# A change to a kernel

A Trainium2 kernel in Tile for eight cores. Each change is traced through the code before it is run; then its result is given, and at the end why.

## The inputs

From the reference program:

~~~python
D_MODEL = 1024
BATCH = 1
SEQ = 2048
DEPTH = 1
CHUNK = 64
POOL_WIDTH = D_MODEL // 2
POOL_WINDOWS = (2, 4, 8, 16)
N_POOL_GROUPS = len(POOL_WINDOWS)
POOL_GROUP = POOL_WIDTH // N_POOL_GROUPS
SB_WIDTH = D_MODEL - POOL_WIDTH
SB_HEAD_DIM = 64
SB_HEADS = SB_WIDTH // SB_HEAD_DIM
Q_BLOCK = 128
D_FF = 4 * D_MODEL
PLE_DIM = 256
IN_WIDTH = POOL_WIDTH + 3 * SB_WIDTH
EPS = 1e-6
kernel_name = "hybrid_pool_stickbreaking_block"
_drawn_inputs = setup_float32
def setup_float32(seed: int = 0) -> dict:
    key = jax.random.key(0)
    ks = jax.random.split(key, 20)
    f32 = jnp.float32
    def nrm(k, shape, fan_in):
        return jax.random.normal(k, shape, f32) * (fan_in ** -0.5)
    def gain(k, shape):
        return 1.0 + 0.05 * jax.random.normal(k, shape, f32)
    return {
        "x": jax.random.normal(ks[0], (BATCH, SEQ, D_MODEL), f32),
        "p": jax.random.normal(ks[1], (DEPTH, BATCH, SEQ, PLE_DIM), f32),
        "g_mix_pre": gain(ks[2], (DEPTH, D_MODEL)),
        "w_in": nrm(ks[3], (DEPTH, D_MODEL, IN_WIDTH), D_MODEL),
        "w_pool": nrm(ks[4], (DEPTH, N_POOL_GROUPS, POOL_GROUP, POOL_GROUP), POOL_GROUP),
        "pool_scale": gain(ks[5], (DEPTH, POOL_WIDTH)),
        "g_sb": gain(ks[6], (DEPTH, SB_WIDTH)),
        "w_out": nrm(ks[7], (DEPTH, D_MODEL, D_MODEL), D_MODEL),
        "g_mix_post": gain(ks[8], (DEPTH, D_MODEL)),
        "g_mlp_pre": gain(ks[9], (DEPTH, D_MODEL)),
        "w_up": nrm(ks[10], (DEPTH, D_MODEL, D_FF), D_MODEL),
        "w_down": nrm(ks[11], (DEPTH, D_FF, D_MODEL), D_FF),
        "g_mlp_post": gain(ks[12], (DEPTH, D_MODEL)),
        "w_ple_gate": nrm(ks[13], (DEPTH, D_MODEL, D_MODEL), D_MODEL),
        "w_ple_proj": nrm(ks[14], (DEPTH, PLE_DIM, D_MODEL), PLE_DIM),
        "g_ple": gain(ks[15], (DEPTH, D_MODEL)),
    }
def setup_float32(seed=0):
    import zlib
    import numpy as np
    out = dict(_drawn_inputs(seed))
    spreads = {}
    factors = {}
    for name, (base, spread) in spreads.items():
        noise = np.random.default_rng([zlib.crc32(name.encode()), seed]).standard_normal(out[name].shape)
        drawn = base * np.exp(spread * noise) if base else spread * noise
        out[name] = __import__('jax').numpy.asarray(drawn.astype(out[name].dtype))
    for name, factor in factors.items():
        out[name] = (out[name] * factor).astype(out[name].dtype)
    return out
def setup_inputs():
    return {k: jnp.asarray(v).astype(jnp.bfloat16) for k, v in setup_float32(0).items()}
~~~

## The kernel

This version passes the check below.

~~~python
import numpy as np
import ml_dtypes
import concourse.bass as bass
from concourse import mybir
BF = mybir.dt.bfloat16
F32 = mybir.dt.float32
AF = mybir.ActivationFunctionType
ALU = mybir.AluOpType
GROUPS = [list(range(8))]
EPS = 1e-6
WINDOWS = (2, 4, 8, 16)
def input_shard_spec():
    return {}
def _tables():
    stat = np.zeros((128, 256), np.float32)
    stat[:, :128] = np.eye(128)
    t = np.arange(128)
    stat[:, 128:] = np.where(t[None, :] < t[:, None], 0.0, -30000.0)
    i = np.arange(128)
    own = np.zeros((8, 128, 4, 128), np.float32)
    halo = np.zeros((8, 32, 2, 4, 128), np.float32)
    d = i[None, :] - i[:, None]
    hd = i[None, :] - (np.arange(16)[:, None] - 16)
    for r in range(8):
        for g, w in enumerate(WINDOWS):
            cnt = np.minimum(128 * r + i + 1, w)[None, :]
            own[r, :, g] = np.where((d >= 0) & (d < w), 1.0 / cnt, 0.0) - (d == 0)
            if r > 0:
                halo[r, :16, 0, g] = np.where(hd < w, 1.0 / w, 0.0)
            halo[r, 16:, 1, g] = np.where(hd < w, 1.0 / w, 0.0)
    bf = ml_dtypes.bfloat16
    return stat.astype(bf), own.reshape(8, 128, 512).astype(bf), halo.reshape(8, 32, 1024).astype(bf)
def kernel(tc, ins, outs):
    nc = tc.nc
    x, p, out = ins["x"], ins["p"], outs[0]
    stat_np, own_np, halo_np = _tables()
    stat_d = nc.inline_tensor(stat_np, name="stat_tab")
    own_d = nc.inline_tensor(own_np, name="own_tab")
    halo_d = nc.inline_tensor(halo_np, name="halo_tab")
    pid = nc.sync.partition_id()
    from contextlib import ExitStack
    with ExitStack() as st:
        cst = st.enter_context(tc.sbuf_pool(name="cst", bufs=1))
        wk = st.enter_context(tc.sbuf_pool(name="wk", bufs=1))
        big = st.enter_context(tc.sbuf_pool(name="big", bufs=1))
        ps = st.enter_context(tc.psum_pool(name="ps", bufs=1))
        SLOT = 8192
        def place(slot, shape, dt, name, byte=0, bufs=1):
            return big.tile(shape, dt, name=name, tag=name, bufs=bufs, offset=slot * SLOT + byte)
        def psum(shape, dt, tag):
            bufs = {"z": 2, "tr": 1, "o": 1, "acc0": 1, "acc1": 1, "mm": 2}[tag]
            return ps.tile(shape, dt, name=tag, tag=tag, bufs=bufs)
        SY = mybir.DependencyInfo(mybir.DependencyClass.Sync, mybir.DependencyReason.DATA)
        def behind(load, inst):
            tc.add_manual_dep(load.ins, inst.ins.name, SY, reason="keeps the DMA queues short for an exchange")
        mh = cst.tile([128, 8], F32, name="mh")
        zero = cst.tile([128, 1], F32, name="zero")
        nc.gpsimd.memset(zero[:], 0.0)
        nc.gpsimd.memset(mh[:], -0.5)
        warm = cst.tile([128, 1], F32, name="warm")
        nc.scalar.activation(warm[:], zero[:], AF.Sigmoid)
        xt = [cst.tile([128, 1024], BF, name=f"x{T}") for T in range(2)]
        xh = place(4, [32, 1024], BF, "xh", 6144)
        for T in range(2):
            nc.sync.dma_start(out=xt[T][:], in_=x[0, bass.ds(pid * 128 + 1024 * T, 128), :])
        stat = cst.tile([128, 256], BF, name="stat")
        nc.scalar.dma_start(out=stat[:], in_=stat_d[:, :])
        ident = stat[:, 0:128]
        dmask = stat[:, 128:256]
        grow = cst.tile([24, 128], BF, name="grow")
        nc.scalar.dma_start(out=grow[0:8, :], in_=ins["g_mix_pre"][0].rearrange("(k p) -> k p", p=128))
        nc.scalar.dma_start(out=grow[8:16, :], in_=ins["g_mlp_pre"][0].rearrange("(k p) -> k p", p=128))
        nc.scalar.dma_start(out=grow[16:20, :], in_=ins["g_sb"][0].rearrange("(k p) -> k p", p=128))
        nc.scalar.dma_start(out=grow[20:24, :], in_=ins["pool_scale"][0].rearrange("(k p) -> k p", p=128))
        w_in = ins["w_in"][0].rearrange("(k p) n -> p k n", p=128)
        w_up = ins["w_up"][0].rearrange("(k p) n -> p k n", p=128)
        w_dn = ins["w_down"][0].rearrange("(f j p) n -> f p j n", p=128, j=4)
        w_gt = ins["w_ple_gate"][0].rearrange("(k p) n -> p k n", p=128)
        win = []
        def load_win(lo, slot):
            w = place(slot, [128, 8, 512], BF, f"win{slot}")
            nc.sync.dma_start(out=w[:], in_=w_in[:, :, lo:lo + 512])
            win.append(w)
        load_win(512, 0)
        load_win(1024, 1)
        nc.sync.dma_start(out=xh[0:16, :], in_=x[0, bass.ds((pid * 128 + 2032) % 2048, 16), :])
        nc.sync.dma_start(out=xh[16:32, :], in_=x[0, bass.ds(pid * 128 + 1008, 16), :])
        load_win(1536, 2)
        load_win(0, 3)
        Mo = [place(7, [128, 512], BF, f"Mo{T}", 3072 + 1024 * T) for T in range(2)]
        Mh = place(7, [32, 2, 512], BF, "Mh", 5120)
        wpool = cst.tile([128, 4, 128], BF, name="wpool")
        pt = [place(4, [128, 256], BF, f"pt{T}", 4608 + 512 * T) for T in range(2)]
        wple = place(6, [128, 2, 1024], BF, "wple")
        gbc = {}
        gbc["g_ple"] = place(6, [128, 1024], BF, "gple", 4096)
        for n in ("g_mix_post", "g_mlp_post"):
            gbc[n] = cst.tile([128, 1024], BF, name=n)
        wout = place(8, [128, 8, 1024], BF, "wout")
        w_ot = ins["w_out"][0].rearrange("(k p) n -> p k n", p=128)
        def load(trig, out_, in_):
            d = nc.sync.dma_start(out=out_, in_=in_)
            if trig is not None:
                behind(d, trig)
        def load_pool(trig):
            load(trig, Mo[0][:], own_d[bass.ds(pid, 1), :, :].rearrange("o p c -> (o p) c"))
            load(None, Mo[1][:], own_d[1, :, :])
            load(None, Mh[:].rearrange("p a b -> p (a b)"), halo_d[bass.ds(pid, 1), :, :].rearrange("o p c -> (o p) c"))
            load(None, wpool[:], ins["w_pool"][0].rearrange("g c d -> c g d"))
        def load_ple(trig):
            for T in range(2):
                load(trig, pt[T][:], p[0, 0, bass.ds(pid * 128 + 1024 * T, 128), :])
            load(trig, wple[:], ins["w_ple_proj"][0].rearrange("(k p) n -> p k n", p=128))
            load_g("g_ple", trig)
        def load_g(n, trig):
            load(trig, gbc[n][:], ins[n][0, :].partition_broadcast(128))
        def load_wout(h, trig):
            ks = slice(4 * h, 4 * h + 4)
            load(trig, wout[:, ks, :], w_ot[:, ks, :])
        def load_up(fc, slot, nm="u", trig=None):
            w = place(slot, [128, 8, 512], BF, f"{nm}{fc}")
            d = nc.sync.dma_start(out=w[:], in_=w_up[:, :, fc * 512:(fc + 1) * 512])
            if trig is not None:
                behind(d, trig)
            return w
        def load_dn(fc, slot, nm="d", trig=None):
            w = place(slot, [128, 4, 1024], BF, f"{nm}{fc}")
            d = nc.sync.dma_start(out=w[:], in_=w_dn[fc])
            if trig is not None:
                behind(d, trig)
            return w
        def load_gt(n, slot, trig=None):
            w = place(slot, [128, 8, 512], BF, f"gt{n}")
            d = nc.sync.dma_start(out=w[:], in_=w_gt[:, :, n * 512:(n + 1) * 512])
            if trig is not None:
                behind(d, trig)
            return w
        rqk = [cst.tile([128, 8, 2, 128], BF, name=f"rqk{T}") for T in range(2)]
        rv = [cst.tile([128, 8, 64], BF, name=f"rv{T}") for T in range(2)]
        ro = [cst.tile([128, 8, 64], BF, name=f"ro{T}") for T in range(2)]
        def rsq(ms, w=1, scale2=None):
            rs = wk.tile([128, 8], F32, name="rs", tag="rs", bufs=6)[0:ms.shape[0], 0:w]
            nc.gpsimd.tensor_scalar(out=rs, in0=ms, scalar1=EPS, scalar2=None, op0=ALU.add)
            nc.gpsimd.tensor_tensor(out=rs, in0=rs, in1=mh[0:ms.shape[0], 0:w], op=ALU.pow)
            return rs
        def square(src, n, scale, ms):
            junk = wk.tile([128, 1024], BF, name="junk", tag="junk", bufs=1)
            nc.scalar.activation(junk[0:src.shape[0], 0:n], src, AF.Square, scale=scale, accum_out=ms)
        def msq():
            return wk.tile([128, 2], F32, name="ms", tag="ms", bufs=6)
        hnT = place(4, [128, 8, 288], BF, "hnT")
        hh = place(7, [128, 8, 32], BF, "hh", 7168)
        mqk = [place(5, [64, 8, 2, 128], BF, f"mqk{T}", 4096 * T) for T in range(2)]
        mv = [place(6, [128, 8, 64], BF, f"mv{T}", 6144 + 1024 * T) for T in range(2)]
        gT = cst.tile([128, 24], F32, name="gT")
        def norm(src, P):
            ms = msq()
            square(src, 1024, 1.0 / 32, ms[0:P, 0:1])
            rs = rsq(ms[0:P, 0:1])
            hn = wk.tile([128, 1024], BF, name="hn", tag="hn", bufs=2)
            nc.vector.tensor_scalar(out=hn[0:P, :], in0=src, scalar1=rs, scalar2=None, op0=ALU.mult)
            return hn
        def halo_T():
            dd["h"] = norm_T(hnH, 32, [], "mm")
        def halo_evac():
            nc.vector.tensor_tensor(out=hh[:], in0=dd["h"][:, :, 0:32], in1=gT[:, 0:8].unsqueeze(2).to_broadcast([128, 8, 32]), op=ALU.mult)
        def norm_T(hn, P, dst, tag="tr"):
            tp = psum([128, 8, 128], BF, tag)
            for k in range(8):
                nc.tensor.transpose(tp[:, k, 0:P], hn[0:P, k * 128:(k + 1) * 128], ident[0:P, 0:P])
            for (lo, n, d) in dst:
                nc.vector.tensor_tensor(out=d, in0=tp[:, :, lo:lo + n], in1=gT[:, 0:8].unsqueeze(2).to_broadcast([128, 8, n]), op=ALU.mult)
            return tp
        colA = (16, 160)
        dd = {}
        def qk(T, c):
            c0 = colA[T]
            q4 = psum([128, 4, 128], F32, "mm")
            for h in range(4):
                for k in range(8):
                    nc.tensor.matmul(q4[:, h, :], lhsT=win[c][:, k, h * 128:(h + 1) * 128], rhs=hnT[:, k, c0:c0 + 128], start=(k == 0), stop=(k == 7))
            dd["qk", T, c] = q4
        def qk_evac(T, c):
            q4 = dd["qk", T, c]
            mv_ = mqk[T][:, :, c, :].rearrange("p (j g) t -> p g j t", g=2)
            nc.vector.tensor_copy(mv_[:, 0], q4[0:64])
            nc.scalar.copy(mv_[:, 1], q4[64:128])
        def vproj(T):
            c0 = colA[T]
            v = psum([128, 512], F32, "mm")
            for k in range(8):
                nc.tensor.matmul(v[:], lhsT=hnT[:, k, c0:c0 + 128], rhs=win[2][:, k, :], start=(k == 0), stop=(k == 7))
            dd["v", T] = v
        def v_evac(T):
            v = dd["v", T]
            nc.vector.tensor_copy(mv[T][:], v[:].rearrange("p (h c) -> p h c", h=8))
        om = [cst.tile([128, 8, 64], BF, name=f"om{T}") for T in range(2)]
        def send_qk(cc, T, sem):
            i1 = cc.remote_dma_broadcast_einops(rqk[T][0:64].rearrange("p s c t -> p s (c t)"), mqk[T][:].rearrange("p s c t -> p s (c t)"), remote_sem=sem, rearrange="R p S f -> S p R f")
            cc.wait_inc(sem, i1, acquire=[rqk[T][:]])
        def send_v(cc, T, sem):
            i2 = cc.remote_dma_broadcast_einops(rv[T][:], mv[T][:], remote_sem=sem, rearrange="R p S f -> S p R f")
            cc.wait_inc(sem, i2, acquire=[rv[T][:]])
        def send_o(cc, T, sem):
            i2 = cc.remote_dma_broadcast_einops(ro[T][:], om[T][:], remote_sem=sem, rearrange="R p S f -> S p R f")
            cc.wait_inc(sem, i2, acquire=[ro[T][:]])
        class Piece:
            pass
        def attention(after):
            pieces = []
            for T in range(2):
                for r in reversed(range(8)):
                    blk = Piece()
                    blk.R = blk.o = None
                    lst = [(T, r + 1)] + ([(0, 8)] if T else [])
                    for pi, (Tk, nb) in enumerate(lst):
                        q = Piece()
                        q.blk, q.T, q.r, q.Tk, q.nb = blk, T, r, Tk, nb
                        q.first, q.last = pi == 0, pi == len(lst) - 1
                        pieces.append(q)
            osm = [wk.tile([128, 8, 64], F32, name=f"os{T}", tag="os", bufs=1) for T in range(1)] * 2
            mso = [cst.tile([128, 8], F32, name=f"mso{T}") for T in range(2)]
            def Z(q):
                blk, n = q.blk, q.nb * 128
                R = q.R = wk.tile([128, 1025], F32, name="R", tag="R", bufs=4)
                if q.first:
                    nc.gpsimd.memset(R[:, n:n + 1], 1.0)
                for c0 in reversed(range(0, q.nb, 4)):
                    c1 = min(c0 + 4, q.nb)
                    z = psum([128, 512], F32, "z")
                    w = (c1 - c0) * 128
                    has = q.first and c1 == q.nb
                    nc.tensor.matmul(z[:, 0:w], lhsT=rqk[q.T][:, q.r, 0, :], rhs=rqk[q.Tk][:, c0:c1, 1, :], start=True, stop=not has)
                    if has:
                        nc.tensor.matmul(z[:, w - 128:w], lhsT=ident, rhs=dmask, start=False, stop=True)
                    nc.scalar.activation(R[:, c0 * 128:c0 * 128 + w], z[:, 0:w], AF.Sigmoid, scale=-0.125)
            def S(q):
                R, n = q.R, q.nb * 128
                if not q.first:
                    nc.vector.tensor_copy(R[:, n:n + 1], q.blk.R[:, 0:1])
                rv_ = R[:, 0:n][:, ::-1]
                nc.vector.tensor_tensor_scan(out=rv_, data0=rv_, data1=zero[:].to_broadcast([128, n]), initial=1.0 if q.first else R[:, n:n + 1], op0=ALU.mult, op1=ALU.add)
                q.blk.R = R
                q.a = wk.tile([128, 1024], BF, name="a", tag="a", bufs=4)
                nc.gpsimd.tensor_tensor(out=q.a[:, 0:n], in0=R[:, 1:n + 1], in1=R[:, 0:n], op=ALU.subtract)
            def TR(q):
                tp = psum([128, 8, 128], BF, "tr")
                for j in range(q.nb):
                    nc.tensor.transpose(tp[:, j, :], q.a[:, j * 128:(j + 1) * 128], ident)
                q.aT = wk.tile([128, 8, 128], BF, name="aT", tag="aT", bufs=2)
                nc.scalar.copy(q.aT[:, 0:q.nb, :], tp[:, 0:q.nb, :])
            ends = ({4: 8, 1: 4, 0: 1}, {4: 8, 1: 4, 0: 1})
            cur = {}
            def AV(q):
                T, r = q.T, q.r
                if q.first and (r == 7 or r + 1 in ends[T]):
                    cur["o"] = psum([128, 4, 64], F32, "o")
                    cur["lo"] = max(lo for lo in ends[T] if lo <= r)
                o, lo = cur["o"], cur["lo"]
                for j in range(q.nb):
                    nc.tensor.matmul(o[:, r - lo, :], lhsT=q.aT[:, j, :], rhs=rv[q.Tk][:, j, :], start=q.first and j == 0, stop=q.last and j == q.nb - 1)
                q.o = o
            def batch(q):
                return q.last and q.r in ends[q.T]
            def N1(q):
                lo, hi = q.r, ends[q.T][q.r]
                nc.vector.tensor_copy(osm[q.T][:, lo:hi, :], q.o[:, 0:hi - lo, :])
            def N2(q):
                for r in range(q.r, ends[q.T][q.r]):
                    square(osm[q.T][:, r, :], 64, 0.125, mso[q.T][:, r:r + 1])
            def N3(q):
                lo, hi = q.r, ends[q.T][q.r]
                q.rs = rsq(mso[q.T][:, lo:hi], hi - lo)
            def N4(q):
                lo, hi = q.r, ends[q.T][q.r]
                nc.vector.tensor_tensor(out=om[q.T][:, lo:hi, :], in0=osm[q.T][:, lo:hi, :], in1=q.rs.unsqueeze(2).to_broadcast([128, hi - lo, 64]), op=ALU.mult)
                if q.r == 0:
                    after(q.T)
            steps, nA = [], None
            N, LA = len(pieces), 3
            def add(cost, f, i):
                if 0 <= i < N:
                    steps.append((cost * pieces[i].nb, lambda: f(pieces[i])))
            def late(f, i):
                if 0 <= i < N and batch(pieces[i]):
                    steps.append((0, lambda: f(pieces[i])))
            for j in range(LA):
                add(128, Z, j)
                add(0, S, j)
            for i in range(N + 2):
                add(128, Z, i + LA)
                late(N2, i - 2)
                add(128, TR, i)
                late(N3, i - 2)
                add(0, S, i + LA)
                late(N4, i - 2)
                if 0 <= i - 2 and pieces[i - 2].T == 0 and pieces[i - 2].r == 0:
                    nA = len(steps)
                add(64, AV, i - 1)
                late(N1, i - 1)
            return steps, nA
        ypT = cst.tile([128, 4, 256], BF, name="ypT")
        us = [place(7, [128, 512], BF, f"us{T}", 1024 * T) for T in range(2)] + [place(7, [32, 512], BF, "ush", 2048)]
        def u_proj(b):
            lo, n = ((16, 128), (160, 128), None)[b] or (0, 32)
            u = psum([128, 512], F32, "mm")
            for k in range(8):
                l = hnT[:, k, lo:lo + n] if b < 2 else hh[:, k, :]
                nc.tensor.matmul(u[0:n, :], lhsT=l, rhs=win[3][:, k, :], start=(k == 0), stop=(k == 7))
            dd["u", b] = u[0:n, :]
        def u_evac(b):
            nc.scalar.copy(us[b][:], dd["u", b])
        def pool_win(T):
            d = psum([128, 4, 128], F32, "mm")
            for g in range(4):
                cs = slice(g * 128, (g + 1) * 128)
                nc.tensor.matmul(d[:, g, :], lhsT=us[T][:, cs], rhs=Mo[T][:, cs], start=True, stop=False)
                nc.tensor.matmul(d[:, g, :], lhsT=us[2][:, cs], rhs=Mh[:, T, cs], start=False, stop=True)
            dd["d", T] = d
        def pool_evac(T):
            d = dd["d", T]
            dd[T] = wk.tile([128, 4, 128], BF, name="dpool", tag="dpool", bufs=2)
            nc.vector.tensor_copy(dd[T][:], d[:])
        def pool_mm(T):
            y = psum([128, 4, 128], F32, "mm")
            for g in range(4):
                nc.tensor.matmul(y[:, g, :], lhsT=wpool[:, g, :], rhs=dd[T][:, g, :], start=True, stop=True)
            dd["y", T] = y
        def y_evac(T):
            y = dd["y", T]
            nc.vector.tensor_tensor(out=ypT[:, :, T * 128:(T + 1) * 128], in0=y[:], in1=gT[:, 20:24].unsqueeze(2).to_broadcast([128, 4, 128]), op=ALU.mult)
        H = (slice(0, 512), slice(512, 1024))
        e = [cst.tile([128, 1024], BF, name=f"e{T}") for T in range(2)]
        pTs = {}
        def ple_T(T):
            tp = psum([128, 2, 128], BF, "mm")
            for k in range(2):
                nc.tensor.transpose(tp[:, k, :], pt[T][:, k * 128:(k + 1) * 128], ident)
            dd["p", T] = tp
        def ple_T_evac(T):
            tp = dd["p", T]
            pT = place((4, 7)[T], [128, 2, 128], BF, f"pT{T}", (5632, 7680)[T])
            nc.vector.tensor_copy(pT[:], tp[:])
            pTs[T] = pT
        def ple_mm(T):
            pe = [psum([128, 512], F32, f"acc{n}") for n in range(2)]
            ms = msq()
            for n in range(2):
                for k in range(2):
                    nc.tensor.matmul(pe[n][:], lhsT=pTs[T][:, k, :], rhs=wple[:, k, H[n]], start=(k == 0), stop=(k == 1))
            dd["pe", T] = pe, ms
        def ple_sq(T):
            pe, ms = dd["pe", T]
            for n in range(2):
                square(pe[n][:], 512, 1.0 / 32, ms[:, n:n + 1])
        def ple_rs(T):
            pe, ms = dd["pe", T]
            nc.gpsimd.tensor_tensor(out=ms[:, 0:1], in0=ms[:, 0:1], in1=ms[:, 1:2], op=ALU.add)
            dd["prs", T] = rsq(ms[:, 0:1])
        def ple_e(T):
            pe, ms = dd["pe", T]
            rs = dd["prs", T]
            for n in range(2):
                nc.vector.scalar_tensor_tensor(out=e[T][:, H[n]], in0=pe[n][:], scalar=rs, in1=gbc["g_ple"][:, H[n]], op0=ALU.mult, op1=ALU.mult)
        ht = [cst.tile([128, 1024], F32, name=f"h{T}") for T in range(2)]
        srs = [cst.tile([128, 1], F32, name=f"srs{T}") for T in range(2)]
        state = [Piece(), Piece()]
        def resid(T, acc, ms, g, base, s=None):
            c = Piece()
            def r1():
                c.m1 = wk.tile([128, 1], F32, name="m1", tag="m1", bufs=4)
                nc.vector.tensor_scalar(out=c.m1[:], in0=ms[:, 1:2], scalar1=ms[:, 0:1], scalar2=1.0, op0=ALU.add, op1=ALU.mult)
                if s is not None:
                    nc.vector.tensor_scalar(out=c.m1[:], in0=c.m1[:], scalar1=s, scalar2=s, op0=ALU.mult, op1=ALU.mult)
                c.rs = rsq(c.m1[:])
            def r2():
                if s is not None:
                    rs2 = wk.tile([128, 1], F32, name="m1", tag="m1", bufs=4)
                    nc.vector.tensor_mul(rs2[:], c.rs, s)
                    c.rs = rs2[:]
                state[T].hb = wk.tile([128, 1024], BF, name="hn", tag="hn", bufs=2)
                for n in range(2):
                    tmp = wk.tile([128, 512], F32, name="tmp", tag="tmp", bufs=2)
                    nc.vector.scalar_tensor_tensor(out=tmp[:], in0=acc[n][:], scalar=c.rs, in1=gbc[g][:, H[n]], op0=ALU.mult, op1=ALU.mult)
                    nc.vector.tensor_add(ht[T][:, H[n]], tmp[:], base[:, H[n]])
            def r3():
                for n in range(2):
                    nc.scalar.copy(state[T].hb[:, H[n]], ht[T][:, H[n]])
            return r1, r2, r3
        def tpose(T, gcol=None):
            hb = state[T].hb
            hT = wk.tile([128, 8, 128], BF, name="h2T", tag="h2T", bufs=2)
            for n in range(2):
                tp = psum([128, 8, 128], BF, ("tr", "mm")[n])
                for k in range(4):
                    nc.tensor.transpose(tp[:, k, :], hb[:, (4 * n + k) * 128:(4 * n + k + 1) * 128], ident)
                ks = slice(4 * n, 4 * n + 4)
                if gcol is None:
                    if n == 0:
                        nc.scalar.copy(hT[:, ks, :], tp[:, 0:4, :])
                    else:
                        nc.vector.tensor_copy(hT[:, ks, :], tp[:, 0:4, :])
                else:
                    nc.vector.tensor_tensor(out=hT[:, ks, :], in0=tp[:, 0:4, :], in1=gT[:, gcol + 4 * n:gcol + 4 * n + 4].unsqueeze(2).to_broadcast([128, 4, 128]), op=ALU.mult)
            state[T].hT = hT
        def mix_steps(T):
            s = state[T]
            def ys():
                tp = s.tp = psum([128, 4, 128], BF, "mm")
                rof = ro[T][:].rearrange("p h c -> p (h c)")
                for k in range(4):
                    nc.tensor.transpose(tp[:, k, :], rof[:, k * 128:(k + 1) * 128], ident)
            def ys_evac():
                tp = s.tp
                s.ysT = wk.tile([128, 4, 128], BF, name="ysT", tag="ysT")
                nc.vector.tensor_tensor(out=s.ysT[:], in0=tp[:], in1=gT[:, 16:20].unsqueeze(2).to_broadcast([128, 4, 128]), op=ALU.mult)
            def half(n):
                if n == 0:
                    s.acc = [psum([128, 512], F32, (f"acc{n}", "z")[T]) for n in range(2)]
                    s.ms = msq()
                for k in range(8):
                    l = ypT[:, k, T * 128:(T + 1) * 128] if k < 4 else s.ysT[:, k - 4, :]
                    nc.tensor.matmul(s.acc[n][:], lhsT=l, rhs=wout[:, k, H[n]], start=(k == 0), stop=(k == 7))
                square(s.acc[n][:], 512, 1.0 / 32, s.ms[:, n:n + 1])
                if n == 1:
                    s.r = resid(T, s.acc, s.ms, "g_mix_post", xt[T])
            def scale():
                ms = msq()
                square(ht[T][:], 1024, 1.0 / 32, ms[:, 0:1])
                s.ms2 = ms
            def scale2():
                ms = s.ms2
                nc.gpsimd.tensor_scalar(out=srs[T][:], in0=ms[:, 0:1], scalar1=EPS, scalar2=None, op0=ALU.add)
                nc.gpsimd.tensor_tensor(out=srs[T][:], in0=srs[T][:], in1=mh[:, 1:2], op=ALU.pow)
            return [(512, ys), (800, None), (0, ys_evac), (4096, lambda: half(0)), (4096, lambda: half(1)), (1200, None), (0, lambda: s.r[0]()), (1200, None),
                    (0, lambda: s.r[1]()), (3500, None), (0, lambda: s.r[2]()), (2000, None), (0, scale), (3000, None), (0, scale2)]
        def mlp_steps(T, order, weights):
            s = state[T]
            steps = [(1024, lambda: tpose(T, 8))]
            ms_, ts_ = {}, {}
            def up(i, half):
                fc = order[i]
                wu = weights[fc][0]
                if half == 0:
                    ms_[i] = psum([128, 4, 128], F32, "mm")
                m = ms_[i]
                for j in (0, 1) if half == 0 else (2, 3):
                    for k in range(8):
                        nc.tensor.matmul(m[:, j, :], lhsT=wu[:, k, j * 128:(j + 1) * 128], rhs=s.hT[:, k, :], start=(k == 0), stop=(k == 7))
            def act(i):
                    m = ms_[i]
                    r_ = wk.tile([128, 4, 128], BF, name="relu", tag="relu", bufs=2)
                    nc.scalar.activation(r_[:], m[:], AF.Relu)
                    ts_[i] = wk.tile([128, 4, 128], BF, name="mT", tag="mT", bufs=3)
                    nc.vector.tensor_mul(ts_[i][:], r_[:], r_[:])
            def down(i, half):
                fc = order[i]
                wd = weights[fc][1]
                last = i == len(order) - 1
                if i == 0 and half == 0:
                    s.acc = [psum([128, 512], F32, f"acc{n}") for n in range(2)]
                    s.ms = msq()
                pairs = [(j, half) for j in range(4)] if last else [(j, n) for j in (2 * half, 2 * half + 1) for n in range(2)]
                for j, n in pairs:
                    nc.tensor.matmul(s.acc[n][:], lhsT=ts_[i][:, j, :], rhs=wd[:, j, H[n]], start=(i == 0 and j == 0), stop=(last and j == 3))
                if last:
                    square(s.acc[half][:], 512, 1.0 / 32, s.ms[:, half:half + 1])
                    if half == 1:
                        s.r = resid(T, s.acc, s.ms, "g_mlp_post", ht[T], s=srs[T][:])
            n = len(order)
            for i in range(n + 1):
                for half in range(2):
                    if i < n:
                        steps.append((2048, lambda i=i, half=half: up(i, half)))
                if i < n:
                    steps.append((0, lambda i=i: act(i)))
                for half in range(2):
                    if i >= 1:
                        steps.append((2048, lambda i=i, half=half: down(i - 1, half)))
            steps += [(1200, None), (0, lambda: s.r[0]()), (1200, None), (0, lambda: s.r[1]()), (3500, None), (0, lambda: s.r[2]())]
            return steps
        ob = [[cst.tile([128, 512], BF, name=f"ob0{n}") for n in range(2)], [place(12 + n, [128, 512], BF, f"ob1{n}") for n in range(2)]]
        def gate_steps(T, wg, after):
            s = state[T]
            def g_(n):
                g = psum([128, 512], F32, "mm")
                for k in range(8):
                    nc.tensor.matmul(g[:], lhsT=s.hT[:, k, :], rhs=wg[n][:, k, :], start=(k == 0), stop=(k == 7))
                gs = wk.tile([128, 512], BF, name="gs", tag="gs", bufs=2)
                nc.scalar.activation(gs[:], g[:], AF.Sigmoid)
                nc.vector.tensor_mul(gs[:], gs[:], e[T][:, H[n]])
                nc.vector.tensor_add(ob[T][n][:], gs[:], ht[T][:, H[n]])
                after(n)
            return [(1024, lambda: tpose(T)), (4096, lambda: g_(0)), (4096, lambda: g_(1))]
        def merge(*tracks):
            items = []
            for ti, (steps, lo, hi) in enumerate(tracks):
                tot = sum(c for c, _ in steps) or 1
                acc = 0
                for i, (c, f) in enumerate(steps):
                    items.append((lo + (hi - lo) * acc / tot, ti, i, f))
                    acc += c
            items.sort(key=lambda t: t[:3])
            for it in items:
                if it[3] is not None:
                    it[3]()
        E_ = mybir.EngineType
        st.enter_context(tc.manual_schedule(engines={E_.PE, E_.Activation, E_.DVE, E_.Pool, E_.SP}))
        hnA = norm(xt[0][:], 128)
        hnB = norm(xt[1][:], 128)
        for T in range(2):
            nc.gpsimd.memset(rqk[T][64:128, :, :, :], 0.0)
        gp = psum([128, 24], BF, "tr")
        nc.tensor.transpose(gp[:], grow[:], ident[0:24, 0:24])
        nc.vector.tensor_copy(gT[:], gp[:])
        norm_T(hnA, 128, [(0, 128, hnT[:, :, 16:144])])
        cm = tc.collective(replica_groups=GROUPS, sems=4, shared_outs=[rqk[0][:], rqk[1][:], rv[0][:], rv[1][:]])
        cc1 = cm.__enter__()
        qk(0, 0)
        qk_evac(0, 0)
        norm_T(hnB, 128, [(0, 128, hnT[:, :, 160:288])])
        qk(0, 1)
        qk_evac(0, 1)
        send_qk(cc1, 0, cc1.sems[0])
        hnH = norm(xh[:], 32)
        vproj(0)
        v_evac(0)
        send_v(cc1, 0, cc1.sems[1])
        load_pool(cc1.last_trigger)
        load_g("g_mix_post", None)
        load_g("g_mlp_post", None)
        load_wout(0, None)
        W = {}
        box = {}
        def e1b(which):
            if which == 0:
                send_qk(cc1, 1, cc1.sems[2])
            else:
                send_v(cc1, 1, cc1.sems[3])
                trig = cc1.last_trigger
                cm.__exit__(None, None, None)
                load_wout(1, trig)
                W[0] = (load_up(0, 10), None)
        def open_e2():
            box["cm"] = tc.collective(replica_groups=GROUPS, sems=2, shared_outs=[ro[0][:], ro[1][:]])
            box["cc"] = box["cm"].__enter__()
        def e2(T):
            cc = box["cc"]
            send_o(cc, T, cc.sems[T])
            trig = cc.last_trigger
            if T == 0:
                W[0] = (W[0][0], load_dn(0, 11, trig=trig))
                W[1] = (load_up(1, 12), load_dn(1, 13))
                load_ple(None)
                W[2] = (load_up(2, 0), load_dn(2, 1))
                W[3] = (load_up(3, 2), load_dn(3, 3))
            else:
                box["trig"] = trig
                box["cm"].__exit__(None, None, None)
        steps, nA = attention(e2)
        G = (400, None)
        L = lambda f, *a: (0, lambda: f(*a))
        P = lambda c, f, *a: (c, lambda: f(*a))
        fill = [P(4096, qk, 1, 0), L(qk_evac, 1, 0), P(4096, qk, 1, 1), L(qk_evac, 1, 1), G, L(e1b, 0), P(4096, vproj, 1), L(v_evac, 1), G, L(e1b, 1), P(512, halo_T), P(4096, u_proj, 0), L(halo_evac), P(4096, u_proj, 1), L(u_evac, 0), P(4096, u_proj, 2), L(u_evac, 1), G, L(u_evac, 2),
                P(1024, pool_win, 0), G, P(1024, pool_win, 1), L(pool_evac, 0), G, L(pool_evac, 1), P(512, pool_mm, 0), P(512, pool_mm, 1), L(y_evac, 0), G, L(y_evac, 1)]
        merge((steps[:nA], 0, 1), (fill, -0.05, 1.0), ([(0, open_e2)], 0.75, 0.75))
        def late(k):
            if k == "u6":
                W[6] = (load_up(6, 10), load_dn(6, 11))
            elif k == "u7":
                W[7] = (load_up(7, 12), load_dn(7, 13))
        m_ = mlp_steps(0, list(range(8)), W)
        m_.insert(1 + 3 + 5, (0, lambda: late("u6")))
        m_.insert(1 + 3 + 5 + 1 + 5, (0, lambda: late("u7")))
        tailA = mix_steps(0)
        tailB = mix_steps(1)
        PT = [P(512, ple_T, 0), P(512, ple_T, 1), G, L(ple_T_evac, 0), L(ple_T_evac, 1), G, P(2048, ple_mm, 0), G, L(ple_sq, 0), G, L(ple_rs, 0), G, G, L(ple_e, 0), P(2048, ple_mm, 1), G, L(ple_sq, 1), G, L(ple_rs, 1), G, G, L(ple_e, 1)]
        def load5():
            W[4] = (load_up(4, 4), load_dn(4, 5))
            W[5] = (load_up(5, 6), load_dn(5, 7))
        PT.append((0, load5))
        chainA = m_[-6:]
        m_ = m_[:-6]
        merge((steps[nA:], 0, 1), (tailA, 0.08, 0.27), (PT, 0.2, 0.32), (m_, 0.25, 1.25), (tailB, 1.05, 1.22))
        wg = [load_gt(n, n, trig=box["trig"]) for n in range(2)]
        gA = gate_steps(0, wg, lambda n: None)
        WB = dict(W)
        WB[0] = (load_up(0, 8, "ru"), load_dn(0, 9, "rd"))
        mB = mlp_steps(1, [7, 6, 5, 4, 3, 0, 1, 2], WB)
        def run(lst):
            for c, f in lst:
                if f is not None:
                    f()
        r1, r2, r3 = chainA[1], chainA[3], chainA[5]
        run([mB[0], r1, mB[1], r2, mB[2], mB[3], mB[4], r3, mB[5], mB[6], gA[0], mB[7], gA[1], mB[8]])
        WB[1] = (load_up(1, 12, "ru"), load_dn(1, 13, "rd"))
        run([mB[9], gA[2]] + mB[10:14])
        WB[2] = (load_up(2, 10, "ru"), load_dn(2, 11, "rd"))
        run(mB[14:29])
        gat = [[place(4, [128, 8, 512], BF, "gatA0"), place(5, [128, 8, 512], BF, "gatA1")], [place(6, [128, 8, 512], BF, "gatB0"), place(7, [128, 8, 512], BF, "gatB1")]]
        def send_out(cc, T, n, sem):
            i2 = cc.remote_dma_broadcast_einops(gat[T][n][:], ob[T][n][:], remote_sem=sem, repeat="R p f -> S p R f")
            cc.wait_inc(sem, i2, acquire=[gat[T][n][:]])
            nc.sync.dma_start(out=out[0, T * 1024:(T + 1) * 1024, H[n]].rearrange("(r p) c -> p r c", p=128), in_=gat[T][n][:])
        with tc.collective(replica_groups=GROUPS, sems=4, shared_outs=[gat[T][n][:] for T in range(2) for n in range(2)]) as cc:
            for n in range(2):
                send_out(cc, 0, n, cc.sems[n])
            run(mB[29:])
            run(gate_steps(1, wg, lambda n: send_out(cc, 1, n, cc.sems[2 + n])))
~~~

## The check

Each version is built for the chip and then run in the instruction-level simulator with its race detector on. The run must end, and the outputs must be finite and agree with the reference within bounds. A version can fail by a data race, a semaphore race, a deadlock, NaN or inf, wrong values, a read of memory that it has not written, or a refusal by the build. The simulator fills memory that was never written with NaN and refuses most reads of bytes that still belong to an earlier tile. Tile gives a tile its slot at its first write; tiles of one tag take their slots in the order in which the code first writes them, while other ready work may be reordered; a deadlock over slots is found when the kernel is built.

## Change 1, to the kernel above

~~~diff
--- before.py
+++ after.py
@@ -249,7 +249,7 @@
                     nc.tensor.transpose(tp[:, j, :], q.a[:, j * 128:(j + 1) * 128], ident)
                 q.aT = wk.tile([128, 8, 128], BF, name="aT", tag="aT", bufs=2)
                 nc.scalar.copy(q.aT[:, 0:q.nb, :], tp[:, 0:q.nb, :])
-            ends = ({4: 8, 1: 4, 0: 1}, {4: 8, 1: 4, 0: 1})
+            ends = ({4: 8, 0: 4}, {4: 8, 1: 4, 0: 1})
             cur = {}
             def AV(q):
                 T, r = q.T, q.r
@@ -287,17 +287,29 @@
             for j in range(LA):
                 add(128, Z, j)
                 add(0, S, j)
-            for i in range(N + 2):
+            for i in range(N + 1):
                 add(128, Z, i + LA)
-                late(N2, i - 2)
+                late(N2, i - 2) if i != 9 else None
                 add(128, TR, i)
-                late(N3, i - 2)
-                add(0, S, i + LA)
-                late(N4, i - 2)
-                if 0 <= i - 2 and pieces[i - 2].T == 0 and pieces[i - 2].r == 0:
+                late(N3, i - 2) if i != 9 else None
+                if i == 7:
+                    add(64, AV, 6)
+                    steps.append((200, None))
+                    add(64, AV, 7)
+                    for f in (N1, N2, N3, N4):
+                        late(f, 7)
                     nA = len(steps)
-                add(64, AV, i - 1)
-                late(N1, i - 1)
+                    add(0, S, 9)
+                    add(0, S, 10)
+                    continue
+                if i != 6:
+                    add(0, S, i + LA)
+                late(N4, i - 2) if i != 9 else None
+                if i != 8:
+                    add(64, AV, i - 1)
+                    late(N1, i - 1)
+            for f in (N2, N3, N4):
+                late(f, N - 1)
             return steps, nA
         ypT = cst.tile([128, 4, 256], BF, name="ypT")
         us = [place(7, [128, 512], BF, f"us{T}", 1024 * T) for T in range(2)] + [place(7, [32, 512], BF, "ush", 2048)]
@@ -540,6 +552,7 @@
                 trig = cc1.last_trigger
                 cm.__exit__(None, None, None)
                 load_wout(1, trig)
+                load_ple(None)
                 W[0] = (load_up(0, 10), None)
         def open_e2():
             box["cm"] = tc.collective(replica_groups=GROUPS, sems=2, shared_outs=[ro[0][:], ro[1][:]])
@@ -551,7 +564,6 @@
             if T == 0:
                 W[0] = (W[0][0], load_dn(0, 11, trig=trig))
                 W[1] = (load_up(1, 12), load_dn(1, 13))
-                load_ple(None)
                 W[2] = (load_up(2, 0), load_dn(2, 1))
                 W[3] = (load_up(3, 2), load_dn(3, 3))
             else:
@@ -561,9 +573,9 @@
         G = (400, None)
         L = lambda f, *a: (0, lambda: f(*a))
         P = lambda c, f, *a: (c, lambda: f(*a))
-        fill = [P(4096, qk, 1, 0), L(qk_evac, 1, 0), P(4096, qk, 1, 1), L(qk_evac, 1, 1), G, L(e1b, 0), P(4096, vproj, 1), L(v_evac, 1), G, L(e1b, 1), P(512, halo_T), P(4096, u_proj, 0), L(halo_evac), P(4096, u_proj, 1), L(u_evac, 0), P(4096, u_proj, 2), L(u_evac, 1), G, L(u_evac, 2),
-                P(1024, pool_win, 0), G, P(1024, pool_win, 1), L(pool_evac, 0), G, L(pool_evac, 1), P(512, pool_mm, 0), P(512, pool_mm, 1), L(y_evac, 0), G, L(y_evac, 1)]
-        merge((steps[:nA], 0, 1), (fill, -0.05, 1.0), ([(0, open_e2)], 0.75, 0.75))
+        fill = [P(4096, qk, 1, 0), L(qk_evac, 1, 0), P(4096, qk, 1, 1), L(qk_evac, 1, 1), G, L(e1b, 0), P(4096, vproj, 1), L(v_evac, 1), G, L(e1b, 1), P(512, halo_T), P(4096, u_proj, 0), L(halo_evac), P(4096, u_proj, 1), L(u_evac, 0)]
+        fillB = [P(4096, u_proj, 2), L(u_evac, 1), G, L(u_evac, 2), P(1024, pool_win, 0), G, P(1024, pool_win, 1), L(pool_evac, 0), G, L(pool_evac, 1), P(512, pool_mm, 0), P(512, pool_mm, 1), L(y_evac, 0), G, L(y_evac, 1)]
+        merge((steps[:nA], 0, 1), (fill, -0.05, 0.95), ([(0, open_e2)], 0.75, 0.75))
         def late(k):
             if k == "u6":
                 W[6] = (load_up(6, 10), load_dn(6, 11))
@@ -581,7 +593,7 @@
         PT.append((0, load5))
         chainA = m_[-6:]
         m_ = m_[:-6]
-        merge((steps[nA:], 0, 1), (tailA, 0.08, 0.27), (PT, 0.2, 0.32), (m_, 0.25, 1.25), (tailB, 1.05, 1.22))
+        merge((steps[nA:], 0, 1), (fillB, 0.0, 0.09), (tailA, 0.1, 0.3), (PT, 0.19, 0.3), (m_, 0.26, 1.3), (tailB, 1.06, 1.27))
         wg = [load_gt(n, n, trig=box["trig"]) for n in range(2)]
         gA = gate_steps(0, wg, lambda n: None)
         WB = dict(W)
~~~

### Trace

1. Hunks in order.
 - `ends[0]` becomes `{4: 8, 0: 4}`: tag `o`, `osm`, `mso[0]`, `om[0]`.
 - The step loop is rewritten: AV 6 and AV 7 plus N1..N4 of piece 7 run at i=7, `nA` moves there, S 9 and S 10 follow it, the loop ends at i=24 and a tail runs N2..N4 for the last piece. Tags `R`, `a`, `aT`, `o`, `tr`.
 - `load_ple(None)` moves from `e2` to `e1b`: `pt`, `wple`, `gple` in slots 4 and 6.
 - `fill` splits; `u_proj(2)` and the pooling go to `fillB`: tag `mm`, `win3`, `us`, `ypT`.
 - The second merge gets new windows for `tailA`, `PT`, `m_`, `tailB`: tags `acc0`, `acc1`, `mm`, `tr`, `z`.

2. Piece list: indices 0..7 are T=0, r=7..0, nb=8..1. Indices 8..23 are T=1 in pairs, nb = 8,8,7,8,6,8,5,8,4,8,3,8,2,8,1,8. N=24, LA=3.
 AV allocates `o` when `q.first and (r == 7 or r + 1 in ends[T])`. For T=0 that is r=7 (lo=4) and r=3 (lo=0, from `max(lo for lo in ends[T] if lo <= r)`). At r=0, r+1=1 is no key, so column 0 of the same `[128, 4, 64]` tile is used. N1 at piece 7 copies `q.o[:, 0:4]` into `osm[:, 0:4]`; N3 has width 4, inside `mh`'s 8. Shapes agree.

3. Is any step lost or doubled? The prelude gives Z and S 0..2. i=0..5 gives Z 3..8, S 3..8, TR 0..5, AV 0..4, N1 of 3 at i=4, N2..N4 of 3 at i=5. i=6: Z9, TR6, AV5, no S. i=7: Z10, TR7, AV6, AV7, N1..N4 of 7, then S9, S10. i=8: Z11, TR8, S11, no AV. i=9: Z12, TR9, S12, AV8. A middle trip, i=16: Z19, TR16, S19, AV15, N1 of 15; its N2..N4 come at i=17. i=24: AV23 and N1 of 23; `late(f, N - 1)` finishes it. Each step occurs exactly once.

4. Slots. `R` has 4: Z10 wants R6's, freed by S6 at i=3; R7..R10 then fill it. Z11 wants R7's, freed by S7. Z12 wants R8's, whose column 0 is last read by S9, placed before Z11. `a` has 4: a9 takes a5's after TR5, a10 a6's after TR6. `aT` has 2: TR7 takes aT5's (AV5 at i=6), TR8 aT6's, TR10 aT8's (AV8 at i=9). `o` has 1: AV4 follows N1 of 3, and AV8 follows N1 of 7. Every holder is finished earlier in the code.

5. Does the first merge still order the exchanges? steps[:nA] costs 14664; Z8 starts at 10112, position 0.690. `fill` costs 21792 over -0.05..0.95; `e1b(0)` at 8592 lands at 0.344 and `e1b(1)` at 13088 lands at 0.551. So `send_qk` for T=1 precedes Z8's read of `rqk[1]`, and `cm.__exit__` precedes `open_e2` at 0.75. `e2(0)` runs at 1.0, with `box["cc"]` present.

6. Does early `load_ple` overwrite live bytes? `hnT` is 0..4608 of slot 4, `pt` is 4608..5632, `xh` starts at 6144. In slot 6 `wple` is 0..4096, `gple` 4096..6144, `mv` from 6144. Disjoint. The first readers come in the second merge.

7. `e2(0)` now issues `load_dn(3,3)` into slot 3 before `u_proj(2)` reads `win3` there. Overwrite or deadlock? The tile's first write has to await the release of `win3`, so SP stalls until `u_proj(2)`. At position 0 of the second merge come S9, S10, Z11, then `u_proj(2)`. Their inputs are `hh` (`halo_evac` in `fill`), `win3`, `rqk`, `zero` and R tiles; none comes from an SP instruction behind that load. `u_proj(2)` needs an `mm` slot: u0's, freed by `u_evac(0)` at 0.95. PE proceeds and SP is released: a stall only. Slots 0, 1, 2 had their last readers in `fill`.

8. `mm` in `fillB`: u1 and u2 live, evacuated, then d0, d1, evacuated, then y0, y1, evacuated by 0.09. `ys` follows at 0.10, and `half(0)` at 0.113 has `ypT` written. The order is sound.

9. `acc0/acc1` in the second merge. `tailA` costs 20404 over 0.1..0.3: half0 0.113, r1 0.205, r2 (last reader of its acc) at 11904, 0.2167. PT costs 9120 over 0.19..0.3: `ple_mm(0)` at 1824, 0.2120. So `ple_mm(0)` now precedes r2 in the code; PE waits there for DVE. Is there a cycle? It needs a DVE instruction between 0.2120 and 0.2167 that depends on PE work behind `ple_mm(0)`.
 steps[nA:] totals 454 units of 64. i=10 starts at 68: Z13 at 0.150, TR10 at 0.185, S13 and AV9 at 98, 0.2159. Only S13 is on DVE in the gap; it scans R13, filled by Z13 ahead of `ple_mm(0)`, with R12 scanned before. Its Pool subtract takes a9's slot, freed by TR9. AV9 feeds nothing in DVE before r2. r1's `rsq` sits in Pool ahead of S13's work. `ple_T_evac` at 0.207 relies on transposes at 0.19. So r2 runs, and PE resumes.

10. The rest of that merge. `ple_e(0)` and `ple_mm(1)` share 0.256, in list order. r3 at 0.251 precedes `tpose(0, 8)` at 0.26. `down(0)` at about 0.404 follows `ple_e(1)` at 0.3, so the acc tiles are free. `load5` at 0.3 is the last of PT, after all readers of slots 4..7, and `up(4)` is near 0.72, so `W[4]` exists. `scale2` at 0.3 precedes the MLP residual.
 `tailB`: `e2(1)` at 1.0 precedes `ys` at 1.06; `ys` and `ys_evac` (1.0735) fall between the two `down` halves of step 6, so no `up` claims `mm` between them. Its `z` tiles come after every Z.

11. Weighing: no certain fault was found. The new waits against code order are SP on `win3` and PE on the acc banks; both are released by work that does not sit behind the waiter. The riskiest new access is `ple_mm(0)` ahead of r2, closed by S13's only matmul input being Z13 at 0.150. The residual doubt is a builder that refuses such an out-of-order release, which would be a deadlock. Forecast: it passes.

Verdict before the run: it passes the check (chance of passing: 77 in 100).

### Result

The version passed the check.

## Why change 1 passed

A near version read memory that it had not written, or went out of bounds:

~~~text
concourse.bass_interp.WorkerFailure: Worker process crashed during simulation: 4 (exit code 1), 5 (exit code 1), 6 (exit code 1), 8 (exit code 1)
Worker 4 raised RuntimeError: Attempt to read data for sbuf tensor os0_321 (id: 70) accessed memory that's uninitialized
(The other workers' errors are in this exception's `raised`, and on stderr.)
~~~

From that version to this one:

~~~diff
--- before.py
+++ after.py
@@ -250,5 +250,5 @@
                 q.aT = wk.tile([128, 8, 128], BF, name="aT", tag="aT", bufs=2)
                 nc.scalar.copy(q.aT[:, 0:q.nb, :], tp[:, 0:q.nb, :])
-            ends = ({4: 8, 1: 4, 0: 1}, {4: 8, 1: 4, 0: 1})
+            ends = ({4: 8, 0: 4}, {4: 8, 1: 4, 0: 1})
             cur = {}
             def AV(q):
~~~

The easiest place to break was piece 6 (T=0, r=1). The rewritten trip `i == 7` runs `AV` for pieces 6 and 7, calls `late(f, 7)` only for piece 7, and leaves by `continue`. The usual `late(N1, i - 1)`, which would be N1 of piece 6, is therefore never reached.

That is harmless only because of `ends = ({4: 8, 0: 4}, ...)`. `batch` is `q.last and q.r in ends[q.T]`, so r=1 is no batch. Pieces 4 to 7 share one `o` tile, and N1 of piece 7 copies `osm[:, 0:4]`.

The near version kept `{4: 8, 1: 4, 0: 1}`. Piece 6 was a batch, lost its N1, yet at i=8 still met `late(N2, i - 2)`. N2 squares `osm` columns 1 to 3. N1 of piece 3 had written 4 to 7 and N1 of piece 7 only column 0. The message, an uninitialized read of `os0_321`, names no instruction, but only N2 and N4 read `osm`, and N4 of piece 6 needs the `q.rs` that N3 makes from N2's `mso`; so by the code N2 is the first reader of columns 1 to 3. `send_o` would also have taken unwritten `om[0]` columns 1 to 3 (not run).

The rule comes from the code and the message: a batch's N1 must write what its N2 reads.

On a chip. No chip run of this version is shown, and a pass in the simulator leaves that open.

The trace in hindsight. The forecast was right. Steps 2 and 3 decided it: one `o` tile for r=3 to 0, N1 of piece 7 over `osm[:, 0:4]`, and every stage found once. The recounted sums hold, among them 14664, 0.344, 0.551, 454 units, 0.2120 against 0.2167, and 1.0735.

Two limits remain. Step 3 does not say that the i=7 `continue` drops N1 of piece 6, harmless only through `ends`, and step 11 names the acc banks as the riskiest access instead. Step 11's doubt about a builder refusing the out-of-order release was a guess; the pass settles it for this build, along with SP's stall on `win3` in step 7.

To carry over. When a loop over pipeline stages gets special trips with `continue`, list every piece that the batch table marks and check that its writer stage (N1 here) still runs before its reader (N2); the table and the skipped trips must change together.
